# A change to a kernel

A Trainium2 kernel in raw Bass. Each change is traced through the code before it is run; then its result is given, and at the end why.

## The inputs

From the reference program:

~~~python
D_MODEL = 1024
BATCH = 1
SEQ = 512
DEPTH = 1
GRID_W = 64
Q_BLOCK = 128
ROPE_THETA = 10000.0
EPS = 1e-6
H_A = 8
QK_NOPE = 64
QK_ROPE = 32
V_DIM_A = 64
Q_LORA = 256
KV_LORA = 128
H_B = 8
KV_B = 2
HD_B = 64
D_FF = 4 * D_MODEL
PLE_DIM = 256
IN_SPLITS = [Q_LORA, KV_LORA + QK_ROPE, H_B * HD_B, KV_B * HD_B, KV_B * HD_B, D_MODEL, D_MODEL]
D_IN = sum(IN_SPLITS)
DEPTH_2 = 2
N_A_LAYERS = DEPTH_2 // 2
N_B_LAYERS = DEPTH_2 - N_A_LAYERS
GDN_HEADS = 8
GDN_DK = 128
GDN_DV = 128
GDN_QK_WIDTH = GDN_HEADS * GDN_DK
GDN_V_WIDTH = GDN_HEADS * GDN_DV
GDN_CONV = 4
GDN_CHUNK = 64
GDN_IN_WIDTH = 2 * GDN_QK_WIDTH + 2 * GDN_V_WIDTH + 2 * GDN_HEADS
FOX_HEADS = 16
FOX_HD = 64
FOX_WIDTH = FOX_HEADS * FOX_HD
FOX_QBLOCK = 128
KV_WIDTH = 2 * FOX_WIDTH + FOX_HEADS
D_FF_2 = int(math.ceil(8 * D_MODEL / 3 / 256) * 256)
RMS_EPS = 1e-6
_drawn_inputs = setup_inputs
def setup_inputs(seed=0):
    out = dict(first_inputs(seed))
    for name, value in second_inputs(seed + 1).items():
        if name != "x":
            out[name + "_2"] = value
    return out
def setup_inputs(seed=0):
    import zlib
    import numpy as np
    out = dict(_drawn_inputs(seed))
    spreads = {}
    factors = {'g_mix': 4.895, 'g_qa': 8.0, 'g_kva': 5.612, 'g_qn': 8.0, 'g_kn': 8.0, 'g_ple': 25.83}
    for name, (base, spread) in spreads.items():
        noise = np.random.default_rng([zlib.crc32(name.encode()), seed]).standard_normal(out[name].shape)
        drawn = base * np.exp(spread * noise) if base else spread * noise
        out[name] = __import__('jax').numpy.asarray(drawn.astype(out[name].dtype))
    for name, factor in factors.items():
        out[name] = (out[name] * factor).astype(out[name].dtype)
    return out
~~~

## The kernel

This version passes the check below. Parts that the changes do not touch are left out, as marked.

~~~python
import math
import numpy as np
P = 128
T = 512
TT = T // P
D = 1024
DT = D // P
EPS = 1e-6
GRID_W = 64
ROPE_THETA = 10000.0
HEADS = 8
NOPE, ROPE, DV_A = 64, 32, 64
# ... lines 13 to 27 left out
SOLVE = 32
# ... lines 29 to 88 left out
class Stage:
# ... lines 90 to 93 left out
    def sem(self, name):
        s = self.stack.enter_context(self.nc.semaphore(f"{self.label}_{name}"))
        self.sems.append(s)
        return s
# ... lines 98 to 117 left out
class Weights:
    def __init__(self, nc, enter, plan, packed):
# ... lines 120 to 124 left out
        self.high = enter(nc.sbuf_tensor("weights_high", [P, 2, CHUNK], f32r))
        self.low = enter(nc.sbuf_tensor("weights_low", [P, 2, CHUNK], f32r))
        self.loaded = [enter(nc.semaphore(f"weights_loaded_{s}")) for s in range(2)]
        self.high_ready = enter(nc.semaphore("weights_high_ready"))
# ... lines 129 to 302 left out
def build_program(nc, w, plan, constants, tables, out):
# ... lines 304 to 320 left out
    with ctx:
        weights = Weights(nc, enter, plan, w["weights"])
        const = enter(nc.sbuf_tensor("const", [P, N_SMALL_CONST], f32))
        gains = enter(nc.sbuf_tensor("gains", [P, N_GAINS], f32))
        conv = enter(nc.sbuf_tensor("conv", [P, N_CONV], f32))
        x = enter(nc.sbuf_tensor("x_stream", [P, DT, T], f32))
        square_sum = enter(nc.sbuf_tensor("square_sum", [P, T], f32))
        psum = enter(nc.psum_tensor("psum", [P, 8, T], f32))
# ... lines 329 to 332 left out
        def gain(name, tile=0):
            at = GAIN_AT[name] + tile
            return gains[:, at:at + 1]
        def product(bank, w_parts, a_parts, first, last):
            (wh, wl), (ah, al) = w_parts, a_parts
# ... lines 338 to 353 stand in the diff
            q_a, k_a = place("q_a", 64, [P, HEADS, T]), place("k_a", 80, [P, HEADS, T])
            v_a, qk_b, v_b = place("v_a", 96, [P, TT, HEADS * DV_A]), place("qk_b", 104, [P, 6, T]), place("v_b", 116, [P, TT, KV_B * HD_B])
            front(gates, split, q_a, k_a, v_a, qk_b, v_b)
            attention("attn", [LatentPair(n, q_a, k_a, v_a) for n in range(HEADS // 2)]
                      + [GroupedPair(n, qk_b, v_b) for n in range(HEADS // 2)], split, at=118)
        def front(gates, split, q_a, k_a, v_a, qk_b, v_b):
# ... lines 360 to 371 left out
            lower, upper = slice(0, HD_B), slice(HD_B, P)
# ... lines 373 to 379 left out
            with stage("front", 152) as s:
                entry = NextEntry(s, "mixer", lambda t: gain("g_mix", t), split, factor, 6, 7, squares)
                latent_stat, head_stat = s.sbuf("latent_stat", [P, 3, 2 * TT], f32), s.sbuf("head_stat", [P, 3, 6 * TT * 2], f32)
                const_in, gains_in, conv_in, table_in = [s.sem(n) for n in ("const_in", "gains_in", "conv_in", "table_in")]
                x_in = [s.sem(f"x_in_{n}") for n in range(4)]
                freed, k_read, tanh_ready = s.sem("freed"), s.sem("k_read"), s.sem("tanh_ready")
                values_turned, values_read = s.sem("values_turned"), s.sem("values_read")
                (latent_squared, latent_added, latent_summed, latent_mean, latent_root, latent_inverted, latent_spread,
                 latent_scaled, latent_high, latent_low) = [s.sem("latent_" + n) for n in (
                    "squared", "added", "summed", "mean", "root", "inverted", "spread", "scaled", "high", "low")]
                head_squared, head_summed, head_mean, head_root, head_inverted, head_spread, normed = [s.sem("head_" + n) for n in (
                    "squared", "summed", "mean", "root", "inverted", "spread", "normed")]
                swapped, scaled, turned_scaled, in_place = [s.sem(n) for n in ("swapped", "scaled", "turned_scaled", "in_place")]
# ... lines 393 to 399 left out
                with nc.Block() as block:
# ... lines 401 to 414 left out
                    def _(pe):
# ... lines 416 to 421 left out
                        def latent_sums():
                            for tile, source, ready in ((0, squares[:, 0, :], 1), (1, turned[:, 0, :], None)):
                                if ready is not None:
# ... lines 425 to 491 left out
                        for n in range(Q_TILES):
                            bank = free(first_q + n)
# ... lines 494 to 520 left out
                    def _(act):
# ... lines 522 to 541 left out
                        for n in range(3):
                            target = q_split[:, 0, n, :] if n < 2 else kv_split[:, 0, :]
                            act.wait_ge(latent_scaled, n + 1)
                            nc.scalar.copy(target, ring[n]).then_inc(latent_high, 1)
# ... lines 546 to 587 left out
                    def _(dve):
# ... lines 589 to 593 left out
                        def rope_tile(n):
                            tile, buffer, at, scale = jobs[n]
# ... lines 596 to 659 left out
                        for n in range(Q_TILES):
                            bank = (first_q + n) % 4
# ... lines 662 to 698 left out
        def attention(label, pairs, out_split, forget=False, prob=None, decayed=None, at=None):
# ... lines 700 to 702 left out
            with stage(label, at) as s:
# ... lines 704 to 706 left out
                (scored, max_ready, exp_ready, inverted, normed, turned, turned_act, attended, high_ready,
                 stored) = [s.sem(n) for n in (
                    "scored", "max_ready", "exp_ready", "inverted", "normed", "turned", "turned_act", "attended",
                    "high_ready", "stored")]
                if forget:
                    identity_16 = s.sbuf("identity_16", [P, P], bf16)
                    bias_16 = s.sbuf("bias_16", [P, P], bf16)
                    bias_ready = s.sem("bias_ready")
# ... lines 715 to 722 left out
                with nc.Block() as block:
# ... lines 724 to 818 left out
                    def _(act):
# ... lines 820 to 822 left out
                        def exponent(step):
# ... lines 824 to 827 left out
                            for head in range(2):
# ... lines 829 to 833 left out
                                nc.scalar.activation(prob_tiles[:, u % 6, 0:n], source, ACT.Exp, bias=small[:, 0, u:u + 1],
                                                     scale=-1.0 if forget else 1.0,
# ... lines 836 to 888 left out
        def whole_tile(chunk, m, bank, split):
            high, low = weights.parts(Chunk(chunk), DT)
            sl = slice(m * P, (m + 1) * P)
            for k in range(DT):
                last = product(psum[:, bank, :], (high[:, k, sl], low[:, k, sl]),
                               (split[:, 0, k, :], split[:, 1, k, :]), k == 0, k == DT - 1)
            last.then_inc(weights.products, 1)
        class NextEntry:
            def __init__(self, s, prefix, gain_at, split, factor, sum_bank, spread_bank, squares=None, root=True):
                self.gain_at, self.split, self.factor, self.squares, self.root_taken = gain_at, split, factor, squares, root
                self.sum_bank, self.spread_bank = sum_bank, spread_bank
                self.stat = s.sbuf(prefix + "_entry_stat", [P, 4, TT], f32)
# ... lines 901 to 910 stand in the diff
                                               in1=self.split[:, 0, k, :].bitcast(f32), op0=ALU.mult,
                                               op1=ALU.subtract).then_inc(self.low_done, 1)
            def square(self, act, k):
                ring = self.squares.shape[1]
                if k > ring:
                    act.wait_ge(self.accumulated, k - ring)
                target = square_sum[:] if k == 0 else self.squares[:, k % ring, :]
                nc.scalar.activation(target, x[:, k, :], ACT.Square).then_inc(self.squared, 1)
            def accumulate(self, dve, k):
                if k == 0:
                    return
                dve.wait_ge(self.squared, k + 1)
                if k >= 2:
# ... lines 924 to 930 stand in the diff
                        if not 0 <= k < DT or 2 * c >= len(banks):
                            continue
                        if k == 0:
                            pe.wait_ge(weights.low_ready, start + c + 1)
# ... lines 935 to 941 stand in the diff
                            last = product(psum[:, banks[2 * c + m], :], (high[:, k, sl], low[:, k, sl]),
                                           (self.split[:, 0, k, :], self.split[:, 1, k, :]), k == 0, k == DT - 1)
                            if k == DT - 1:
                                last.then_inc(weights.products, 1)
            def sum_squares(self, pe, accumulated=None):
                pe.wait_ge(self.accumulated if accumulated is None else accumulated, DT - 1)
# ... lines 948 to 951 left out
            def spread_factor(self, pe):
# ... lines 953 to 956 left out
                last.then_inc(self.spread, 1)
# ... lines 958 to 960 left out
            def copy_factor(self, act):
                act.wait_ge(self.spread, 1)
# ... lines 963 to 973 left out
        class Merge:
            def __init__(self, s, attended, gates, merged, part):
                self.attended, self.gates, self.merged, self.part, self.start = attended, gates, merged, part, weights.start["merge"]
                self.product_read, self.summed, self.high_ready, self.low_done = [
                    s.sem(f"merge_{n}") for n in ("product_read", "summed", "high_ready", "low_done")]
            def sync(self, sp):
                weights.load_for(sp, "merge")
            def tensor(self, pe):
                for i in range(2):
                    for c in range(2):
# ... lines 984 to 986 left out
                        for m in range(4):
                            if i == 1:
                                pe.wait_ge(self.product_read, 4 * c + m + 1)
                            sl = slice(m * P, (m + 1) * P)
                            for k in range(4):
                                a = 4 * c + k
                                last = product(psum[:, 4 * c + m, :], (high[:, k, sl], low[:, k, sl]),
                                               (self.attended[:, 0, a, :], self.attended[:, 1, a, :]), k == 0, k == 3)
                            last.then_inc(weights.products, 1)
            def scalar(self, act):
                weights.split_high(act, Chunk(self.start + 1))
                for i in range(2):
                    weights.split_high(act, Chunk(self.start + 2 * i + 2))
                    for m in range(4):
                        act.wait_ge(self.summed, 4 * i + m + 1)
                        nc.scalar.activation(self.merged[:, 0, 4 * i + m, :], self.part[:, 0, m, :], ACT.Copy,
                                             scale=0.5).then_inc(self.high_ready, 1)
                    weights.split_high(act, Chunk(self.start + 2 * i + 3))
            def vector(self, dve):
                def gate(i, c, m):
                    chunk = self.start + 2 * i + c
                    dve.wait_ge(weights.products, weights.tiles_before[chunk] + m + 1)
                    if i == 1:
                        dve.wait_ge(self.low_done if c == 0 else self.summed, m + 1)
                    nc.vector.scalar_tensor_tensor(out=self.part[:, c, m, :], in0=self.gates[:, DT * c + 4 * i + m, :], scalar=1.0,
                                                   in1=psum[:, 4 * c + m, :], op0=ALU.add, op1=ALU.mult).then_inc(self.product_read, 1)
                def low(i, m):
                    dve.wait_ge(self.high_ready, 4 * i + m + 1)
                    nc.vector.scalar_tensor_tensor(out=self.merged[:, 1, 4 * i + m, :], in0=self.part[:, 0, m, :], scalar=0.5,
                                                   in1=self.merged[:, 0, 4 * i + m, :].bitcast(f32),
                                                   op0=ALU.mult, op1=ALU.subtract).then_inc(self.low_done, 1)
# ... lines 1018 to 1031 left out
        class MixerOut:
            def __init__(self, s, merge, entry):
                self.merge, self.entry, self.start = merge, entry, weights.start["mixer_out"]
                self.added = s.sem("mixer_added")
            def sync(self, sp):
                weights.load_for(sp, "mixer_out")
            def tensor(self, pe):
# ... lines 1039 to 1045 left out
                for t in range(2, DT):
                    if t % 2 == 0:
                        pe.wait_ge(weights.low_ready, start + t // 2 + 1)
                    if t >= 4:
                        pe.wait_ge(self.added, t - 3)
                    whole_tile(start + t // 2, t % 2, t % 4, merged)
            def scalar(self, act):
                for t in range(DT):
                    act.wait_ge(self.added, t + 1)
# ... lines 1055 to 1058 left out
            def vector(self, dve):
# ... lines 1060 to 1062 left out
                for t in range(DT):
                    dve.wait_ge(weights.products, weights.tiles_before[self.start] + t + 1)
                    nc.vector.tensor_tensor(out=x[:, t, :], in0=psum[:, t % 4, :], in1=x[:, t, :], op=ALU.add).then_inc(self.added, 1)
# ... lines 1066 to 1071 left out
        class Mlp:
            half_tiles, half_chunks = 16, 8
            out_bank = (6, 7, 4, 5, 0, 1, 2, 3)
            def __init__(self, s, before, entry, following, embedding, hidden_high, hidden_low, rings):
# ... lines 1076 to 1079 left out
                self.rectified, self.squared, self.high_ready, self.hidden_ready, self.read, self.added = [s.sem(f"mlp_{n}") for n in (
# ... lines 1081 to 1091 left out
            def tensor(self, pe):
# ... lines 1093 to 1103 left out
                def down(half, c):
# ... lines 1105 to 1107 left out
                    for m in range(DT):
# ... lines 1109 to 1115 left out
                        sl = slice(m * P, (m + 1) * P)
# ... lines 1117 to 1121 left out
                pe.wait_ge(self.before.added, 6)
# ... lines 1123 to 1162 left out
            def vector(self, dve):
                def scale(half, m):
# ... lines 1165 to 1217 left out
            def high(self, act):
                act.wait_ge(self.p_in, 16)
                for t in range(2):
                    nc.scalar.copy(self.p_split[:, 0, t, :], self.p_tiles[:, t, :]).then_inc(self.high_ready, 1)
# ... lines 1222 to 1239 left out
        class PleGate:
# ... lines 1241 to 1249 left out
            def tensor(self, pe):
                bank = Mlp.out_bank
# ... lines 1252 to 1267 left out
            def scalar(self, act):
# ... lines 1269 to 1274 left out
                for t in range(DT + 1):
                    if t < DT:
# ... lines 1277 to 1279 left out
                        nc.scalar.activation(self.tanh[:, t % 2, :], self.pre[:, t % 2, :], ACT.Tanh, scale=0.5).then_inc(self.tanh_ready, 1)
                    if 1 <= t < DT:
                        act.wait_ge(self.added, t)
# ... lines 1283 to 1286 left out
                act.wait_ge(self.added, DT)
                self.following.square(act, DT - 1)
                self.following.first_high(act, DT - 1)
            def vector(self, dve):
# ... lines 1291 to 1294 left out
                for t in range(DT + 2):
# ... lines 1296 to 1303 left out
                    if 1 <= t <= DT:
                        dve.wait_ge(self.tanh_ready, t)
                        if t >= 3:
                            dve.wait_ge(self.added, t - 2)
# ... lines 1308 to 1311 left out
                        nc.vector.tensor_tensor(out=x[:, t - 1, :], in0=x[:, t - 1, :], in1=self.gated[:, (t - 1) % 2, :],
                                                op=ALU.add).then_inc(self.added, 1)
# ... lines 1314 to 1318 left out
        class FinalEntry:
            sum_bank, factor_bank, residual_bank = 6, 7, 6
            def __init__(self, s, first_split, split, scratch, residual_factor):
# ... lines 1322 to 1326 left out
                (self.gains_ready, self.first_high_done, self.first_low_done, self.squared, self.gain_squared, self.accumulated,
                 self.gain_accumulated, self.summed, self.steps, self.rooted, self.inverted, self.spread, self.factor_ready,
                 self.residual_spread, self.residual_ready, self.scaled, self.high_done, self.low_done) = [s.sem(f"final_{n}") for n in (
# ... lines 1330 to 1336 left out
            def first_high(self, act, t):
                if t == 0:
                    act.wait_ge(self.gains_ready, 1)
                nc.scalar.activation(self.first_split[:, 0, t, :], x[:, t, :], ACT.Copy,
                                     scale=self.gains[:, t:t + 1]).then_inc(self.first_high_done, 1)
# ... lines 1342 to 1348 left out
            def square(self, act, t):
# ... lines 1350 to 1353 left out
                nc.scalar.activation(self.gain_sum if t == 0 else self.gain_squares[:, t % 2, :], x[:, t, :], ACT.Square,
                                     scale=gain("g_final", t)).then_inc(self.gain_squared, 1)
# ... lines 1356 to 1395 left out
            def spread_factors(self, pe):
# ... lines 1397 to 1400 left out
                last.then_inc(self.spread, 1)
# ... lines 1402 to 1406 left out
            def copy_factor(self, act):
                act.wait_ge(self.spread, 1)
# ... lines 1409 to 1412 left out
            def high(self, act, t):
                act.wait_ge(self.scaled, t + 1)
                nc.scalar.copy(self.split[:, 0, t, :], self.ring[:, t % 4, :]).then_inc(self.high_done, 1)
            def operand(self, dve):
                dve.wait_ge(self.factor_ready, 1)
                for t in range(DT + 1):
                    if t < DT:
                        nc.vector.scalar_tensor_tensor(out=self.ring[:, t % 4, :], in0=x[:, t, :], scalar=self.gains[:, t:t + 1],
                                                       in1=self.factor, op0=ALU.mult, op1=ALU.mult).then_inc(self.scaled, 1)
                    if t >= 1:
                        dve.wait_ge(self.high_done, t)
                        nc.vector.tensor_tensor(out=self.split[:, 1, t - 1, :], in0=self.ring[:, (t - 1) % 4, :],
                                                in1=self.split[:, 0, t - 1, :].bitcast(f32), op=ALU.subtract).then_inc(self.low_done, 1)
# ... lines 1426 to 1430 left out
        class Closing:
            def __init__(self, s, prefix, gain_after, out_bank, last_tiles, ring, factor, following,
                         next_chunk, next_squares, floor=None):
                self.gain_after, self.out_bank, self.last_tiles, self.floor = gain_after, out_bank, last_tiles, floor
                self.entry, self.next_chunk, self.next_squares = following, next_chunk, next_squares
                self.squares, self.saved_tiles, self.scaled = ring[:, 0:2, :], ring[:, 2:4, :], ring[:, 4:8, :]
                self.factor = factor
                self.stat = s.sbuf(prefix + "_closing_stat", [P, 4, TT], f32)
                (self.squared, self.accumulated, self.saved, self.summed, self.mean, self.root, self.inverted) = [
                    s.sem(f"{prefix}_{n}") for n in (
# ... lines 1441 to 1446 stand in the diff
                pe.wait_ge(self.saved, 1)
                pe.wait_ge(self.accumulated, DT - 2)
                for j in range(TT):
                    last = nc.tensor.matmul(psum[:, self.out_bank[0], j:j + 1], square_sum[:, j * P:(j + 1) * P], ones, start=True, stop=True)
# ... lines 1451 to 1453 left out
                for j in range(TT):
                    last = nc.tensor.matmul(psum[:, self.out_bank[1], j:j + 1], self.squares[:, (DT - 1) % 2, j * P:(j + 1) * P], ones,
# ... lines 1456 to 1458 left out
                bank = self.out_bank[1]
                for j in range(TT):
                    last = nc.tensor.transpose(psum[:, bank, j * P:(j + 1) * P], self.stat[:, 2, j:j + 1].broadcast_to([P, P]),
                                            identity)
                last.then_inc(self.spread, 1)
            def load_roots(self, act):
                nc.scalar.activation(self.stat[:, 3, 0:1], ones, ACT.Sqrt)
            def square(self, act, m):
# ... lines 1467 to 1469 left out
                target = square_sum[:] if m == 0 else self.squares[:, m % 2, :]
                nc.scalar.activation(target, psum[:, self.out_bank[m], :], ACT.Square).then_inc(self.squared, 1)
                if m < 2:
                    nc.scalar.activation(self.saved_tiles[:, m, :], psum[:, self.out_bank[m], :], ACT.Copy,
                                         scale=self.gain_after(m)).then_inc(self.saved, 1)
# ... lines 1475 to 1485 stand in the diff
                dve.wait_ge(self.squared, m + 1)
                if m >= 2:
                    dve.wait_ge(self.accumulated, m - 1)
                nc.vector.tensor_tensor(out=square_sum[:], in0=square_sum[:], in1=self.squares[:, m % 2, :],
                                        op=ALU.add).then_inc(self.accumulated, 1)
            def factors(self, dve):
                stat = self.stat
                dve.wait_ge(self.part_summed, 1)
                part = psum[:, self.out_bank[0], 0:TT]
                if self.floor is None:
# ... lines 1496 to 1500 left out
                dve.wait_ge(self.summed, 1)
                nc.vector.scalar_tensor_tensor(out=stat[:, 0, :], in0=psum[:, self.out_bank[1], 0:TT], scalar=1.0 / D, in1=stat[:, 0, :],
                                               op0=ALU.mult, op1=ALU.add).then_inc(self.mean, 1)
                dve.wait_ge(self.root, 1)
# ... lines 1505 to 1515 stand in the diff
                                            op=ALU.mult).then_inc(self.scaled_ready, 1)
                    return
                nc.vector.scalar_tensor_tensor(out=target, in0=psum[:, self.out_bank[m], :], scalar=self.gain_after(m),
                                               in1=self.factor[:], op0=ALU.mult, op1=ALU.mult).then_inc(self.scaled_ready, 1)
            def add(self, dve, m, added):
                dve.wait_ge(self.scaled_ready, m + 1)
# ... lines 1522 to 1528 stand in the diff
                    self.add(dve, m, self.added)
                for m in (DT - 2, DT - 1):
                    self.entry.low(dve, m)
                for m in range(1, DT):
# ... lines 1533 to 1537 left out
        class TokenClosing:
            def __init__(self, s, banks, last_tiles, floor, turned_x, end_gain, results, junk):
                self.banks, self.last_tiles, self.floor = banks, last_tiles, floor
                self.turned_x, self.end_gain, self.results, self.junk = turned_x, end_gain, results, junk
                self.stat = s.sbuf("end_stat", [P, 5, 2 * TT], f32)
                (self.gain_in, self.x_turned, self.x_kept, self.squared, self.total, self.mean, self.rooted, self.inverted, self.scaled,
                 self.first_added, self.second_added, self.stored) = [s.sem("end_" + n) for n in (
                    "gain_in", "x_turned", "x_kept", "squared", "total", "mean", "rooted", "inverted", "scaled", "first_added",
# ... lines 1546 to 1566 left out
            def scalar(self, act):
# ... lines 1568 to 1570 left out
                for j in range(TT):
                    for half in range(2):
# ... lines 1573 to 1576 left out
                        nc.scalar.activation(self.junk[:, half, :], psum[:, self.banks[n], :], ACT.Square,
# ... lines 1578 to 1581 left out
            def gpsimd(self, pool):
                for j in range(TT):
                    pool.wait_ge(self.scaled, 2 * j + 1)
                    nc.gpsimd.tensor_tensor(out=self.results[:, 2 * j, :], in0=self.results[:, 2 * j, :], in1=self.turned_x[:, j, 0:T],
                                            op=ALU.add).then_inc(self.first_added, 1)
            def vector(self, dve):
                stat = self.stat
                def add(j):
                    dve.wait_ge(self.scaled, 2 * j + 2)
# ... lines 1591 to 1594 left out
                for j in range(TT):
# ... lines 1596 to 1606 left out
                    for half in range(2):
                        n = 2 * j + half
                        nc.vector.scalar_tensor_tensor(out=self.results[:, n, :], in0=psum[:, self.banks[n], :], scalar=stat[:, 3, j:j + 1],
                                                       in1=self.end_gain[:, half * T:(half + 1) * T], op0=ALU.mult,
                                                       op1=ALU.mult).then_inc(self.scaled, 1)
                add(TT - 1)
        class Projection:
# ... lines 1614 to 1618 left out
            def tensor(self, pe):
                start, split, before, out_bank = self.start, self.split, self.before, self.closing.out_bank
                def free(bank):
                    if before is not None:
                        before.wait_bank(pe, bank)
                    return bank
                pe.wait_ge(weights.low_ready, start + 1)
                high, low = weights.parts(Chunk(start), DT)
                for k in range(DT):
                    if before is not None:
                        before.wait_tile(pe, k)
                    for m in range(2):
                        sl = slice(m * P, (m + 1) * P)
                        last = product(psum[:, free(out_bank[m]) if k == 0 else out_bank[m], :], (high[:, k, sl], low[:, k, sl]),
# ... lines 1633 to 1635 left out
                for c in range(1, self.chunks):
                    pe.wait_ge(weights.low_ready, start + c + 1)
                    for m in range(2):
                        whole_tile(start + c, m, free(out_bank[2 * c + m]), split)
# ... lines 1640 to 1662 left out
        class GatedFeedForward:
            def __init__(self, s, label, entry, before, closing, hidden, ring):
# ... lines 1665 to 1668 left out
                (self.gate_ready, self.tanh_ready, self.gated_ready, self.inner_ready, self.high_ready, self.hidden_ready) = [
                    s.sem(f"{label}_{n}") for n in (
                        "gate_ready", "tanh_ready", "gated_ready", "inner_ready", "high_ready", "hidden_ready")]
            turns = (4, 6, 8, 10)
            @staticmethod
            def bank_of(f):
                return 2 * (f % 3)
            def sync(self, sp):
# ... lines 1677 to 1683 stand in the diff
                self.entry.spread_factor(pe)
                whole_tile(start + 2, 1, bank_of(2) + 1, split)
                for f in range(3, f_tiles):
                    pe.wait_ge(weights.low_ready, start + f + 1)
# ... lines 1688 to 1691 left out
                    if self.by_tokens and f in self.turns:
                        if f == 4:
                            pe.wait_ge(self.before.added, DT)
                            pe.wait_ge(self.entry.factor_ready, 1)
                        self.closing.turn_x(pe, self.turns.index(f))
                for c in range(self.down_chunks):
# ... lines 1698 to 1700 left out
                    for m in range(DT):
# ... lines 1702 to 1708 left out
                        for k in range(2):
                            first, end = c == k == 0, c == self.down_chunks - 1 and k == 1
                            if self.by_tokens:
                                j, half = m // 2, m % 2
                                token, sl = slice(j * P, (j + 1) * P), slice(half * T, (half + 1) * T)
                                last = product(psum[:, self.closing.banks[m], :], [hidden[:, n, 2 * c + k, token] for n in range(2)],
                                               (high[:, k, sl], low[:, k, sl]), first, end)
                            else:
                                sl = slice(m * P, (m + 1) * P)
                                last = product(psum[:, self.closing.out_bank[m], :], (high[:, k, sl], low[:, k, sl]),
# ... lines 1719 to 1722 left out
            def scalar(self, act):
# ... lines 1724 to 1728 left out
                for f in range(f_tiles):
# ... lines 1730 to 1732 left out
                    nc.scalar.activation(self.tanh[:, f % 2, :], self.gate[:, f % 2, :], ACT.Tanh, scale=0.5).then_inc(self.tanh_ready, 1)
# ... lines 1734 to 1747 left out
            def vector(self, dve):
# ... lines 1749 to 1756 left out
                for f in range(f_tiles):
                    bank = self.bank_of(f)
# ... lines 1759 to 1761 left out
                    nc.vector.tensor_tensor(out=self.gate[:, f % 2, :], in0=psum[:, bank, :], in1=entry.factor[:],
# ... lines 1763 to 1772 left out
                    nc.vector.scalar_tensor_tensor(out=self.inner[:, f % 2, :], in0=self.gated[:, f % 2, :], scalar=0.5,
                                                   in1=psum[:, bank + 1, :], op0=ALU.mult, op1=ALU.mult).then_inc(self.inner_ready, 1)
# ... lines 1775 to 1786 left out
        def copy_to(target, scale=None):
# ... lines 1788 to 1792 left out
        def gdn_project(ahead_of, split, qkv, z2, lower, columns, scratch, kept, spare, inverses):
# ... lines 1794 to 1812 left out
            with stage("gdn_in", 133) as s:
# ... lines 1814 to 1828 left out
                (bank_free, tap_done, convolved, tanh_ready, activated, z_read, squared, rows_summed, rows_logged, logs_turned, selector_ready, consts_in, col_dve, col_act, col_pe,
                 rows_written, diff_ready, diff_exp, kk_done, lower_ready, solver_in, made, taken, eye_in, rows_at) = [s.sem(n) for n in (
# ... lines 1831 to 1833 left out
                grown_in = [s.sem(f"grown_in_{n}") for n in range(2)]
                blocks_out, written, zeroed = s.sem("blocks_out"), s.sem("written"), s.sem("zeroed")
                ba_ready, ba_turned, first_scaled = s.sem("ba_ready"), s.sem("ba_turned"), s.sem("first_scaled")
# ... lines 1837 to 1848 left out
                with nc.Block() as block:
# ... lines 1850 to 2006 left out
                    def _(act):
# ... lines 2008 to 2020 left out
                        for o in range(n_tiles):
# ... lines 2022 to 2027 left out
                            nc.scalar.activation(mixed[:, o % 2, :], psum[:, bank_of(o), :], ACT.Copy,
                                                 scale=conv[:, tile + 3 * n_tiles:tile + 3 * n_tiles + 1]).then_inc(tap_done, 1)
# ... lines 2030 to 2225 left out
        class GdnChain:
            def __init__(self, s, qkv, z2, lower, columns, kept, spare, inverses, split):
# ... lines 2228 to 2254 left out
                def bank(job):
# ... lines 2256 to 2263 left out
                def tensor(pe):
# ... lines 2265 to 2359 left out
                    def outputs(n):
                        for half in range(2):
# ... lines 2362 to 2366 left out
                            for i, h in enumerate(half_heads[half]):
                                target = psum[:, b, i * P:(i + 1) * P]
# ... lines 2369 to 2507 left out
                def vector(dve):
# ... lines 2509 to 2537 left out
                    def level5(n):
                        for p, name in ((0, "u5"), (0, "t5"), (1, "u5")):
# ... lines 2540 to 2543 left out
                            target = inverse_t[rows, n, :, z:z + SOLVE] if name == "u5" else inverse[rows, n, :, 0:SOLVE]
                            nc.vector.tensor_scalar(target, source, -1.0, None, ALU.mult).then_inc(u5_ready, 1)
# ... lines 2546 to 2608 left out
                    def last_gate(half):
                        n = TT - 1
                        at = slice(n * GH + 4 * half, n * GH + 4 * half + 4)
# ... lines 2612 to 2614 left out
                        for i, h in enumerate(half_heads[half]):
# ... lines 2616 to 2620 left out
                    def lows(n, halves_of=(0, 1)):
                        for half in halves_of:
                            at = slice(4 * half, 4 * half + 4)
# ... lines 2624 to 2668 left out
        class ForgetIn:
            def __init__(self, s, entry, before, query_gain, query_split, keys, queries, values, minus_c, minus_c_in, rows):
# ... lines 2671 to 2676 left out
                (self.query_high, self.query_low, self.evicted, self.values_read, self.bias_in, self.gated, self.step,
                 self.exp_ready, self.ln_ready, self.written) = [s.sem(n) for n in (
                    "query_high", "query_low", "evicted", "values_read", "bias_in", "gated", "step", "exp_ready", "ln_ready", "written")]
                self.banks = (6, 7, 2, 3, 5, 0)
# ... lines 2681 to 2689 left out
            def value_done(self, side, j):
                return weights.tiles_before[self.start + self.first_value + 2 * side + 1] + j + 1
            def sync(self, sp):
                sp.dma_start(self.bias[:], w["b_forget_2"].rearrange("(h a) -> h a", a=1)).then_inc(self.bias_in, 16)
# ... lines 2694 to 2700 stand in the diff
                at = 256 - FOX_HEADS - 64
                for k in range(DT):
                    last = product(psum[0:64 + FOX_HEADS, self.forget_bank, :], [y[:, k, at:at + 64 + FOX_HEADS] for y in parts],
                                   (split[:, 0, k, :], split[:, 1, k, :]), k == 0, k == DT - 1)
                last.then_inc(weights.products, 1)
                self.entry.spread_factor(pe)
                for o in range(4, 2 * DT):
# ... lines 2708 to 2713 left out
                    whole_tile(self.chunk_of(o), o % 2, self.banks[o % 6], split if o < DT else self.query_split)
# ... lines 2715 to 2732 left out
            def scalar(self, act):
                start, entry = self.start, self.entry
                weights.split_high(act, Chunk(start + 2))
                for k in range(DT):
                    nc.scalar.activation(self.query_split[:, 0, k, :], x[:, k, :], ACT.Copy,
                                         scale=self.query_gain(k)).then_inc(self.query_high, 1)
# ... lines 2739 to 2743 left out
                nc.scalar.activation(self.e, self.size, ACT.Exp, scale=-1.0).then_inc(self.exp_ready, 1)
# ... lines 2745 to 2755 left out
                for side in range(2):
                    weights.split_high(act, Chunk(start + self.first_value + 2 * side + 2))
                    for j in range(TT):
                        act.wait_ge(weights.products, self.value_done(side, j))
                        nc.scalar.activation(self.values[:, j, side * T:(side + 1) * T], psum[:, self.value_banks[j], :], ACT.Copy,
                                             scale=entry.stat[:, 2, j:j + 1]).then_inc(self.values_read, 1)
                    if side == 0:
                        weights.split_high(act, Chunk(start + self.first_value + 3))
            def vector(self, dve):
# ... lines 2765 to 2775 left out
                def evict(o):
                    dve.wait_ge(weights.products, self.tile_done(o))
                    source = psum[:, self.banks[o % 6], :]
# ... lines 2779 to 2809 left out
        gates, split = place("gates", 0, [P, 2 * DT, T]), place("split", 32, [P, 2, DT, T], f32r)
# ... lines 2811 to 2820 left out
        columns, scratch = place("gdn_kept_columns", 120, [P, 8, TT * GH]), place("gdn_scratch", 121, [P, 6, T])
# ... lines 2822 to 2878 left out
        def projection(s, label, layer, entry, operand, before=None):
# ... lines 2880 to 2883 left out
        def feed_forward(s, layer, entry, before, following=None, next_chunk=None, next_squares=None):
            label = f"ffn{layer}"
            banks, last_tiles = (6, 7, 2, 3, 4, 5, 0, 1), weights.tiles_before[weights.end(label) - 1]
# ... lines 2887 to 2991 left out
~~~

## The check

Each version is built for the chip and then run in the instruction-level simulator with its race detector on. The run must end, and the outputs must be finite and agree with the reference within bounds. A version can fail by a data race, a semaphore race, a deadlock, NaN or inf, wrong values, a read of memory that it has not written, or a refusal by the build. The simulator fills memory that was never written with NaN and refuses most reads of bytes that still belong to an earlier tile. The race detector takes semaphore waits and drains, with what follows from them, as order. Queue order serves between TensorE's matmuls and transposes, except in the row-tile case below; on another engine it does not order a compute instruction's write after an earlier compute instruction's read, whatever the distance. It also counts as data races, when nothing orders them, two engines on one PSUM bank and 32-partition quadrant, reads included; two matmuls from different row tiles of one tiling mode into one bank and quadrant; and two Pool instructions in which different Q7 cores both read or both write the same 16 partitions, the cores being counted from each operand's start partition. A wait on an engine's compute instruction covers its earlier compute instructions. Most reads of SBUF or PSUM bytes last written under another tensor's name are refused, padding included.

## Change 1, to the kernel above

~~~diff
--- before.py
+++ after.py
@@ -338,16 +338,26 @@
             nc.tensor.matmul(bank, wh, ah, start=first, stop=False)
             nc.tensor.matmul(bank, wh, al, start=False, stop=False)
             return nc.tensor.matmul(bank, wl, ah, start=False, stop=last)
-        def product_by_parts(pe, k, banks, w_parts, x_parts, high_done, low_done):
+        token_halves = (slice(0, T // 2), slice(T // 2, T))
+        def product_by_parts(pe, k, banks, w_parts, x_parts, high_done, low_done, half_done=None):
             (wh, wl), (xh, xl) = w_parts, x_parts
             columns = [(bank, slice(m * P, (m + 1) * P)) for m, bank in enumerate(banks)]
-            pe.wait_ge(high_done, k + 1)
-            for bank, sl in columns:
-                nc.tensor.matmul(psum[:, bank, :], wh[:, k, sl], xh, start=k == 0, stop=False)
-                nc.tensor.matmul(psum[:, bank, :], wl[:, k, sl], xh, start=False, stop=False)
+            if k == 0 and half_done is not None:
+                for side, tokens in enumerate(token_halves):
+                    pe.wait_ge((half_done, high_done)[side], 1)
+                    bank, sl = columns[0]
+                    for n, weight in enumerate((wh, wl)):
+                        nc.tensor.matmul(psum[:, bank, tokens], weight[:, k, sl], xh[:, tokens], start=side == n == 0, stop=False,
+                                         skip_group_check=True)
+            else:
+                pe.wait_ge(high_done, k + 1)
+            for bank, sl in columns if k or half_done is None else columns[1:]:
+                nc.tensor.matmul(psum[:, bank, :], wh[:, k, sl], xh, start=k == 0, stop=False, skip_group_check=half_done is not None)
+                nc.tensor.matmul(psum[:, bank, :], wl[:, k, sl], xh, start=False, stop=False, skip_group_check=half_done is not None)
             pe.wait_ge(low_done, k + 1)
             for bank, sl in columns:
-                last = nc.tensor.matmul(psum[:, bank, :], wh[:, k, sl], xl, start=False, stop=k == DT - 1)
+                last = nc.tensor.matmul(psum[:, bank, :], wh[:, k, sl], xl, start=False, stop=k == DT - 1,
+                                        skip_group_check=half_done is not None)
                 if k == DT - 1:
                     last.then_inc(weights.products, 1)
         def block_one(gates, split):
@@ -901,10 +911,15 @@
                 (self.high_done, self.low_done, self.summed, self.mean, self.rooted, self.inverted, self.spread,
                  self.factor_ready) = [s.sem(f"{prefix}_entry_{n}") for n in (
                     "high_done", "low_done", "summed", "mean", "rooted", "inverted", "spread", "factor_ready")]
+                self.half_done = s.sem(f"{prefix}_entry_half_done")
                 if squares is not None:
                     self.squared, self.accumulated = s.sem(prefix + "_entry_squared"), s.sem(prefix + "_entry_accumulated")
             def high(self, act, k):
                 nc.scalar.activation(self.split[:, 0, k, :], x[:, k, :], ACT.Copy, scale=self.gain_at(k)).then_inc(self.high_done, 1)
+            def first_high(self, act, side):
+                tokens = token_halves[side]
+                nc.scalar.activation(self.split[:, 0, 0, tokens], x[:, 0, tokens], ACT.Copy,
+                                     scale=self.gain_at(0)).then_inc((self.half_done, self.high_done)[side], 1)
             def low(self, dve, k):
                 dve.wait_ge(self.high_done, k + 1)
                 nc.vector.scalar_tensor_tensor(out=self.split[:, 1, k, :], in0=x[:, k, :], scalar=self.gain_at(k),
@@ -924,7 +939,7 @@
                     dve.wait_ge(self.accumulated, k - 1)
                 nc.vector.tensor_tensor(out=square_sum[:], in0=square_sum[:], in1=self.squares[:, k % self.squares.shape[1], :],
                                         op=ALU.add).then_inc(self.accumulated, 1)
-            def first_chunks(self, pe, start, banks):
+            def first_chunks(self, pe, start, banks, by_halves=False):
                 lag = 1 if start + 1 in weights.apart else 4
                 for i in range(DT + lag):
                     for c, k in ((0, i), (1, i - lag)):
@@ -935,7 +950,7 @@
                         high, low = weights.parts(Chunk(start + c), DT)
                         if c == 0:
                             product_by_parts(pe, k, banks[0:2], (high, low), (self.split[:, 0, k, :], self.split[:, 1, k, :]),
-                                             self.high_done, self.low_done)
+                                             self.high_done, self.low_done, self.half_done if by_halves else None)
                             continue
                         for m in range(2):
                             sl = slice(m * P, (m + 1) * P)
@@ -1441,6 +1456,7 @@
                         "squared", "accumulated", "saved", "result_summed", "result_mean", "result_root", "result_inverted")]
                 (self.spread, self.factor_copied, self.scaled_ready) = [
                     s.sem(f"{prefix}_{n}") for n in ("result_spread", "factor_copied", "scaled_ready")]
+                self.half_scaled, self.half_added = s.sem(f"{prefix}_half_scaled"), s.sem(f"{prefix}_half_added")
                 self.added, self.next_squared, self.next_summed, self.part_summed, self.part_mean = [
                     s.sem(f"{prefix}_{n}") for n in ("added", "next_squared", "next_summed", "part_summed", "part_mean")]
             def tensor(self, pe):
@@ -1475,11 +1491,16 @@
             def scalar(self, act):
                 act.wait_ge(self.mean, 1)
                 nc.scalar.activation(self.stat[:, 1, :], self.stat[:, 0, :], ACT.Sqrt).then_inc(self.root, 1)
+                act.wait_ge(self.half_added, 1)
+                self.entry.first_high(act, 0)
                 act.wait_ge(self.scaled_ready, 1)
                 nc.scalar.copy(self.factor[:], psum[:, self.out_bank[1], :]).then_inc(self.factor_copied, 1)
                 for m in range(DT):
                     act.wait_ge(self.added, m + 1)
-                    self.entry.high(act, m)
+                    if m == 0:
+                        self.entry.first_high(act, 1)
+                    else:
+                        self.entry.high(act, m)
                     target = square_sum[:] if m == 0 else self.next_squares[:, m, :]
                     nc.scalar.activation(target, x[:, m, :], ACT.Square).then_inc(self.next_squared, 1)
             def accumulate(self, dve, m):
@@ -1505,11 +1526,6 @@
                 nc.vector.reciprocal(stat[:, 2, :], stat[:, 1, :]).then_inc(self.inverted, 1)
             def scale(self, dve, m):
                 target = self.scaled[:, m % 4, :]
-                if m == 0:
-                    dve.wait_ge(self.spread, 1)
-                    nc.vector.tensor_tensor(out=target, in0=self.saved_tiles[:, m, :], in1=psum[:, self.out_bank[1], :],
-                                            op=ALU.mult).then_inc(self.scaled_ready, 1)
-                    return
                 if m == 1:
                     dve.wait_ge(self.factor_copied, 1)
                     nc.vector.tensor_tensor(out=target, in0=self.saved_tiles[:, m, :], in1=self.factor[:],
@@ -1522,7 +1538,15 @@
                 nc.vector.tensor_tensor(out=x[:, m, :], in0=x[:, m, :], in1=self.scaled[:, m % 4, :], op=ALU.add).then_inc(added, 1)
             def vector(self, dve):
                 self.factors(dve)
-                for m in range(DT):
+                dve.wait_ge(self.spread, 1)
+                for side, tokens in enumerate(token_halves):
+                    nc.vector.tensor_tensor(out=self.scaled[:, 0, tokens], in0=self.saved_tiles[:, 0, tokens],
+                                            in1=psum[:, self.out_bank[1], tokens],
+                                            op=ALU.mult).then_inc((self.half_scaled, self.scaled_ready)[side], 1)
+                    dve.wait_ge((self.half_scaled, self.scaled_ready)[side], 1)
+                    nc.vector.tensor_tensor(out=x[:, 0, tokens], in0=x[:, 0, tokens], in1=self.scaled[:, 0, tokens],
+                                            op=ALU.add).then_inc((self.half_added, self.added)[side], 1)
+                for m in range(1, DT):
                     self.scale(dve, m)
                     if m >= 2:
                         self.entry.low(dve, m - 2)
@@ -1677,7 +1701,7 @@
                 weights.load_for(sp, self.label)
             def tensor(self, pe):
                 start, f_tiles, split, bank_of, hidden = self.start, self.f_tiles, self.entry.split, self.bank_of, self.hidden
-                self.entry.first_chunks(pe, start, (0, 1, 2, 3))
+                self.entry.first_chunks(pe, start, (0, 1, 2, 3), True)
                 self.entry.sum_squares(pe, self.before.next_summed)
                 pe.wait_ge(weights.low_ready, start + 3)
                 whole_tile(start + 2, 0, bank_of(2), split)
@@ -2694,7 +2718,7 @@
                 weights.load_for(sp, "fox_in")
             def tensor(self, pe):
                 start, split = self.start, self.entry.split
-                self.entry.first_chunks(pe, start, self.banks[0:4])
+                self.entry.first_chunks(pe, start, self.banks[0:4], True)
                 self.entry.sum_squares(pe, self.before.next_summed)
                 pe.wait_ge(weights.low_ready, start + 3)
                 parts = weights.parts(Chunk(start + 2), DT)
~~~

### Trace

1. The hunks in order.
- `product_by_parts` gains `half_done`; at k = 0 the first column (`banks[0]`) is built in two 256-column halves, and `skip_group_check` is passed when halves are used.
- `NextEntry` gains `half_done` and `first_high(act, side)`, which writes `split[:, 0, 0, tokens]` from `x[:, 0, tokens]`.
- `first_chunks` gains `by_halves`.
- `Closing` gains `half_scaled` and `half_added`.
- `Closing.scalar` waits for `half_added`, runs `first_high(act, 0)` before the factor copy, and `first_high(act, 1)` in place of `high(act, 0)`.
- `scale` loses its m = 0 branch; `vector` does tile 0 in halves, then loops over m = 1..7.
- `GatedFeedForward.tensor` and `ForgetIn.tensor` pass `True`.

2. Accumulation bits in `banks[0]`. `start=side == n == 0` chains to side == 0 and n == 0. The calls are: side 0 wh (start), side 0 wl, side 1 wh, side 1 wl. Does side 1, without start, add onto old data of columns 256..511? The Trainium skill's PSUM page says that a first matmul clears the bits over the whole 2 KiB bank on the quadrants it writes, and that a later one overwrites where the bit is clear. M is 128, so all four quadrants are cleared. Side 1 wh overwrites, side 1 wl adds, the low matmul with `xl` adds over all 512, and k = 1..7 add. The value is the same sum as before.

3. The other columns. With k = 0 the loop takes `columns[1:]`, so `banks[1]` gets its own start and its wl term; the xl loop covers both columns. For k ≥ 1 all columns run after `high_done` ≥ k + 1. Products rise only at k = 7, once per column, as before. No term is dropped or doubled. Operands are slices of 256 columns of f32r at a 1024-byte offset, legal for a moving operand.

4. Semaphore counts on DVE. Half 0: multiply increments `half_scaled` to 1, the wait passes, add increments `half_added` to 1. Half 1: `scaled_ready` 1, then `added` 1. At m = 1 `scale` makes `scaled_ready` 2, and `add` waits for 2 and makes `added` 2. At m = 7 both reach 8. These match the old numbers, so `act.wait_ge(self.added, m + 1)` and `next_squared` keep their meaning. `half_done` and `half_added` have one increment each in the printed code, so no other increment can meet their waits.

5. Can the new waits form a cycle? ACT issues the square root, then waits for `half_added`. DVE reaches it through `factors` (needs `root`, already issued) and `spread` (PE, which needs `inverted` from DVE). Half 0 needs only `saved_tiles` and the spread bank. ACT then waits for `scaled_ready` 1, which DVE raises without ACT. DVE at m = 1 waits for `factor_copied`, which ACT gives after `first_high(act, 0)`. PE waits for `half_done`, then `high_done`; neither waits on PE again. No cycle appears. The weight splits behind `weights.low_ready` are in left-out lines, but none is moved by the diff.

6. PSUM reads of `out_bank[1]`. DVE reads it in both halves; ACT copies all of it into `factor` after `scaled_ready` ≥ 1, whose increment is on the second DVE read, and a wait on a DVE instruction covers the first. So DVE and ACT do not meet in that bank.

7. PE now starts earlier. Formerly its first product waited for `high_done` 1, issued after the factor copy; now it starts at `half_done` 1, while DVE may read `out_bank[1]` for half 1 and ACT may still copy from it. Which bank does PE write in that window? Only `banks[0]`, as `columns[0]` alone is halved; `banks[1]` follows `high_done` 1, which follows the factor copy on ACT. For `ForgetIn`, `self.banks` begins (6, 7) and the feed-forward's banks are (6, 7, 2, ...): PE writes 6, the readers are in 7. Different banks cannot collide.

8. The feed-forward case writes bank 0. The preceding closing's `out_bank` is in left-out lines. Banks 0 and 1 were already written after `added` 1 only, when just `out_bank[0]` and `out_bank[1]` are free (tiles 0 and 1 live in `saved_tiles`, the others still wait for `scale`). So banks 0 and 1 are those two; their order is not printed. If bank 0 is `out_bank[0]`, it is safe as in step 7; the reversed order would be a collision. The printed order (6, 7) against (6, 7) for the other pair, and the halving of only the first column, point to the safe order.

9. Who last reads `out_bank[0]`? ACT squares and saves tile 0, and DVE reads the part sum in `factors`. Both stand before `half_added` in their queues, and `half_done` is raised by ACT after that wait. PE's overwrite is ordered.

10. SBUF overlaps. ACT reads `x[:, 0, 0:256]` after `half_added` while DVE writes 256..511: disjoint bytes. ACT writes `split[:, 0, 0, 256:512]` while PE reads 0..255: disjoint. `low(0)` waits for `high_done` 1, which covers the earlier ACT half. Earlier PE reads of `split` precede the spread transposes in PE's queue, and `half_added` follows `spread`. Tile 0's ACT square follows `added` 1.

11. Ring reuse on DVE, where queue order does not protect a write after a read. `scaled` slot 0 is rewritten at m = 4. By then `low(1)`, run at m = 3, waited for `high_done` 2, which follows `added` 2 on ACT, covering both half adds of tile 0. Closed, with the same chain for slots 1 to 3.

12. Banks 2 and 3 of the second chunk. With lag 1, its first product follows the `low_done` 2 wait at k = 1; `low(1)` comes after `scale(3)`, so `out_bank[2]` and `out_bank[3]` are read. Lag 4 waits longer. The loop body for m ≥ 1 is unaltered.

13. Callers. Does every `by_halves` entry get `first_high`? Both users name `self.before.next_summed`, a `Closing` field, and `Closing.scalar` always runs both sides. `FinalEntry.first_high` takes a tile index, but it shows no `low(dve, m)`, which `Closing.vector` calls, so it is not a Closing's following entry. Mixer entries keep `high`. The removed m = 0 branch has no other printed caller. `token_halves` is a local that the nested classes close over. Three more semaphore names per stage are unique by prefix; the total cannot be formed, but growth is small.

14. Weighing. The riskiest new access is PE writing `banks[0]` while DVE and ACT still read the spread bank; it is closed by `bank, sl = columns[0]` together with `pe.wait_ge(high_done...)` ahead of the other column, for (6, 7) exactly and for banks 0 and 1 up to their unprinted order. A collision there would be the first fault; nothing printed leads to one. The forecast is a pass.

Verdict before the run: it passes the check (chance of passing: 87 in 100).

### Result

The version passed the check.

## Why change 1 passed

A near version failed with a data race:

~~~text
PsumBankConflict: PSUM bank conflict (core 0): PE WRITE(psum) and the earlier DVE READ(psum) both use PSUM bank 1, partitions 0-31, and nothing orders them: the earlier instruction is DVE instruction #1037 and engine PE is only synchronized with DVE instructions through #1036.
Prior Instruction I-12708 : DVE TensorTensor out=[dt.float32@ring2_set+2304:[[4096, 128], [1, 256]]] in=[dt.float32@ring2_set+1280:[[4096, 128], [1, 256]], dt.float32@psum_set+768:[[4096, 128], [1, 256]]] op=AluOpType.mult  update:S[mixed_gdn_out_scaled_ready]++1
[cut]
~~~

From that version to this one:

~~~diff
--- before.py
+++ after.py
@@ -346,14 +346,13 @@
                 for side, tokens in enumerate(token_halves):
                     pe.wait_ge((half_done, high_done)[side], 1)
-                    for bank, sl in columns:
-                        nc.tensor.matmul(psum[:, bank, tokens], wh[:, k, sl], xh[:, tokens], start=side == 0, stop=False,
-                                         skip_group_check=True)
-                        nc.tensor.matmul(psum[:, bank, tokens], wl[:, k, sl], xh[:, tokens], start=False, stop=False,
+                    bank, sl = columns[0]
+                    for n, weight in enumerate((wh, wl)):
+                        nc.tensor.matmul(psum[:, bank, tokens], weight[:, k, sl], xh[:, tokens], start=side == n == 0, stop=False,
                                          skip_group_check=True)
             else:
                 pe.wait_ge(high_done, k + 1)
-            for bank, sl in columns if k or half_done is None else ():
-                nc.tensor.matmul(psum[:, bank, :], wh[:, k, sl], xh, start=k == 0, stop=False)
-                nc.tensor.matmul(psum[:, bank, :], wl[:, k, sl], xh, start=False, stop=False)
+            for bank, sl in columns if k or half_done is None else columns[1:]:
+                nc.tensor.matmul(psum[:, bank, :], wh[:, k, sl], xh, start=k == 0, stop=False, skip_group_check=half_done is not None)
+                nc.tensor.matmul(psum[:, bank, :], wl[:, k, sl], xh, start=False, stop=False, skip_group_check=half_done is not None)
             pe.wait_ge(low_done, k + 1)
             for bank, sl in columns:
~~~

It holds because the early half writes only one PSUM bank. `Closing.vector` multiplies tile 0 by `psum[:, self.out_bank[1], tokens]` in two halves. The add after the first half increments `half_added`, ACT answers with `half_done`, and PE may start while the second multiply still reads `out_bank[1]`.

`bank, sl = columns[0]` confines that start to `banks[0]`. The other column, `columns[1:]`, is issued after side 1's `pe.wait_ge((half_done, high_done)[side], 1)`. That increment comes from `first_high(act, 1)`, which stands behind the `added` wait and behind ACT's factor copy, so both readers are done.

The near version ran `for bank, sl in columns:` inside each half. Its message names bank 1 and a DVE read at `psum_set+768`, that is 512 + 256: the second half of bank 1. The read increments `mixed_gdn_out_scaled_ready`, so it is the second multiply, #1037. PE was synchronized only through #1036, likely the first half's add. The PE instruction is not printed; likely it is side 0's first matmul into bank 1.

The deciding rule stands in the check and on the Trainium skill's PSUM page: two engines on one bank and quadrant need an order, even in disjoint columns. The values hold because one start clears the whole bank's bits, so side 1 overwrites, as that page states.

On a chip. No chip run of this version is shown, and a pass in the simulator leaves that open.

The trace in hindsight. The forecast was right. Step 7 decided it: only `columns[0]` starts early while the spread bank is read.

Step 14 is false in one quote: "`pe.wait_ge(high_done...)` ahead of the other column". At k = 0 by halves that line is in the skipped `else`; the wait is side 1's `(half_done, high_done)[side]`. Step 13's "Three more semaphore names per stage" is too wide: a `NextEntry` adds one and a `Closing` two.

Steps 8, 9, 12 and 13 lean on left-out lines: the preceding `out_bank`, where ACT squares, and which entry follows. The near run settles step 8's main doubt for `mixed_gdn_out`: `out_bank[1]` is bank 1. The pass leaves no checked conflict in the other pair or in the second chunk.

To carry over. When a matmul is started on half of its input, list the PSUM banks and quadrants that other engines still read for the other half, and check that the early matmuls write none of them, since disjoint columns of one bank and quadrant still conflict when nothing orders them.
